# A change to a kernel

A Trainium2 kernel in Tile for eight cores. Each change is traced through the code before it is run; then its result is given, and at the end why.

## The inputs

From the reference program:

~~~python
D_MODEL = 1024
BATCH = 1
SEQ = 256
DEPTH = 2
N_META = 16
CHUNK = 64
Q_BLOCK = 128
FRONT_PAD = Q_BLOCK - N_META
EPS = 1e-6
NEG = -1e30
ROPE_THETA = 10000.0
GROUP_W = D_MODEL // 4
GLA_HEADS = 4
GLA_DK = GROUP_W // GLA_HEADS // 2
GLA_DV = GROUP_W // GLA_HEADS
GLA_GATE_RANK = 16
GLA_TAU = 16.0
RET_HEADS = 4
RET_DK = GROUP_W // RET_HEADS
RET_DV = GROUP_W // RET_HEADS
MLA_HEADS = 4
MLA_Q_RANK = 192
MLA_KV_RANK = 64
MLA_NOPE = 64
MLA_ROPE = 32
MLA_DV = GROUP_W // MLA_HEADS
DIFF_HEADS = 4
DIFF_DK = 32
DIFF_DV = GROUP_W // DIFF_HEADS
D_FF = 2816
N_EXPERTS = 8
TOP_K = 2
D_FF_EXPERT = 3584
N_DENSE = (DEPTH + 1) // 2
N_MOE = DEPTH // 2
D_IN = sum(SPLIT_SIZES)
kernel_name = "hybrid_parallel_heads_gla_ret_mla_diff_moe"
~~~

The reference program's inputs, by name, type and shape, before any split over the cores:

~~~text
x: bfloat16 [1, 256, 1024]
meta_tokens: bfloat16 [16, 1024]
attn_norm: bfloat16 [2, 1024]
w_in: bfloat16 [2, 1024, 2864]
gla_w_gate: bfloat16 [2, 16, 128]
gla_b_gate: bfloat16 [2, 128]
gla_norm: bfloat16 [2, 64]
ret_norm: bfloat16 [2, 64]
mla_q_norm: bfloat16 [2, 192]
mla_w_uq: bfloat16 [2, 192, 384]
mla_kv_norm: bfloat16 [2, 64]
mla_w_ukv: bfloat16 [2, 64, 512]
diff_lambda: bfloat16 [2, 4, 32]
diff_norm: bfloat16 [2, 64]
w_out: bfloat16 [2, 1024, 1024]
ffn_norm: bfloat16 [2, 1024]
ffn_w_gate: bfloat16 [1, 1024, 2816]
ffn_w_up: bfloat16 [1, 1024, 2816]
ffn_w_down: bfloat16 [1, 2816, 1024]
moe_router: bfloat16 [1, 1024, 8]
moe_w_gate: bfloat16 [1, 8, 1024, 3584]
moe_w_up: bfloat16 [1, 8, 1024, 3584]
moe_w_down: bfloat16 [1, 8, 3584, 1024]
final_norm: bfloat16 [1024]
~~~

## The kernel

This version passes the check below. Parts that the changes do not touch are left out, as marked.

~~~python
import math
import numpy as np
import ml_dtypes
from concourse import mybir, bass
F32, F16, BF = mybir.dt.float32, mybir.dt.float16, mybir.dt.bfloat16
ACT = mybir.ActivationFunctionType
ALU = mybir.AluOpType
AX = mybir.AxisListType
GROUPS = [list(range(8))]
ALL = ("core_a", "core_b", "hbm")
T, NX, NM = 272, 256, 16
CAP = 96
OFF = dict(gq=0, gk=128, gv=256, lr=512, gog=528, rq=784, rk=1040, rv=1296, rog=1552,
           cq=1808, ckv=2000, kpe=2064, dq=2096, dk=2352, dv=2608)
KB1, QB4, QB5, KB3, KB4, QB1, QB2, QB3, VB, NW = 0, 128, 256, 320, 448, 560, 688, 816, 944, 1136
# ... lines 16 to 75 left out
def kernel(tc, ins, outs):
# ... lines 77 to 90 left out
    with es:
# ... lines 92 to 96 left out
        WP = mx_es.enter_context(tc.tile_pool(name="wp", bufs=1))
        TP = mx_es.enter_context(tc.tile_pool(name="tp", bufs=1))
        def ps(shape, dt=F32, tag=None):
            if tag is None:
                tag, turn[0] = turn[0], 1 - turn[0]
            return PS[tag].tile(shape, dt, name="psb", tag="psb")
# ... lines 103 to 105 left out
        def warm(n, dep=None):
            w = ps([128, 512])
            if dep is not None:
# ... lines 109 to 113 left out
        zz = P.tile([128, 256], BF, name="zz")
        v.memset(zz[:], 0.0)
        xin = TP.tile([128, 2, 1024], BF, name="xin", tag="ta_")
        min_ = TP.tile([16, 1024], BF, name="min_", tag="mx")
        cb = P.tile([128, 640 + CAP], BF, name="cb")
        nrm = P.tile([32, 128], BF, name="nrm")
# ... lines 120 to 127 left out
        idb, on1k, bdg, on1 = cb[:, 0:128], cb[:, 128:256], cb[:, 256:384], cb[:, 384:512]
        idh = ch[:, 0:128]
        triu, iota = cb[:, 512:640], cb[:, 640:640 + CAP]
        rw = P.tile([128, 8, 8], BF, name="rw")
        def load_win(li, mid=None):
            w = WP.tile([128, 8, NW], BF, name="win", tag="win")
            src = ins["w_in"][li].rearrange("(k p) c -> p k c", p=128)
            eng = [sy, sy]
            n = [0]
            def ld(dst, col, width):
                eng[n[0] % 2].dma_start(out=w[:, :, dst:dst + width], in_=src[:, :, col])
                n[0] += 1
            def hd(name, width):
                return bass.ds(head * width + OFF[name], width)
            g.memset(w[:, :, QB2 + 64:QB2 + 96], 0.0)
            ld(QB4, slice(OFF["cq"], OFF["cq"] + 288), 288)
            ld(KB3 + 96, hd("gk", 32), 32)
            ld(KB1, hd("rk", 64), 64)
            ld(KB4 + 96, slice(OFF["lr"], OFF["lr"] + 16), 16)
            ld(KB1 + 64, hd("dk", 64), 64)
            if mid:
                mid()
# ... lines 150 to 161 stand in the diff
                cp(w[:, :, KB4 + 64 + a:KB4 + 64 + a + 16], w[:, :, KB3 + 64 + b:KB3 + 64 + b + 16])
            for a, b in ((0, 32), (32, 0)):
                cp(w[:, :, KB4 + a:KB4 + a + 32], w[:, :, KB1 + b:KB1 + b + 32])
        pin = tc.keep_in_program_order
        def prep_q(w, li):
            for a, b in ((0, 32), (32, 0)):
                pin(v.tensor_copy(w[:, :, QB2 + a:QB2 + a + 32], w[:, :, QB1 + b:QB1 + b + 32]))
        def prep_v(w, li):
            wv = w[:, :, VB + 64:VB + 128]
            wm = WP.tile([128, 8, 1], F32, name=f"wm{li}")
            pin(v.tensor_reduce(out=wm[:, :, 0], in_=wv, axis=AX.X, op=ALU.add))
            v.tensor_scalar(out=wm[:], in0=wm[:], scalar1=1 / 64, scalar2=None, op0=ALU.mult)
            pin(g.tensor_tensor(out=wv, in0=wv, in1=wm[:].to_broadcast([128, 8, 64]), op=ALU.subtract))
        def load_small(li, q):
            d = {"li": li}
            d["wg"] = WP.tile([128, 32], BF, name=f"wg{li}")
            d["sc"] = sc = WP.tile([128, 6], BF, name=f"sc{li}")
            d["uq"] = WP.tile([128, 2, 160], BF, name=f"uq{li}")
            d["ukv"] = WP.tile([64, 128], BF, name=f"ukv{li}")
            d["lv"] = WP.tile([128, 4, 32], BF, name=f"lv{li}")
# ... lines 182 to 207 left out
        def prep_lam(d):
            li = d["li"]
            lam_init = 0.8 - 0.6 * math.exp(-0.3 * li)
            lv = d["lv"]
            pr = TP.tile([128, 2, 32], F32, name="pr", tag="pr")
            pin(v.tensor_tensor(out=pr[:], in0=lv[:, 0:4:2, :], in1=lv[:, 1:4:2, :], op=ALU.mult))
            sm2 = TP.tile([128, 2], F32, name="sm2", tag="sm2")
            v.tensor_reduce(out=sm2[:], in_=pr[:], axis=AX.X, op=ALU.add)
            ee = TP.tile([128, 2], F32, name="ee", tag="ee")
            s.activation(ee[:], sm2[:], ACT.Exp)
            nl = WP.tile([128, 1], F32, name=f"nlam{li}")
            v.scalar_tensor_tensor(out=nl[:], in0=ee[:, 1:2], scalar=-lam_init, in1=ee[:, 0:1], op0=ALU.add, op1=ALU.subtract)
            d["nlam"] = nl
        cf = WP.tile([128, 1632], F16, name="cf")
        smk = WP.tile([128, 288], BF, name="smk")
        bq = P.tile([128, 128], F32, name="bq")
        def mid():
            sy.dma_start(out=cf[:, 800:1632], in_=d_f32[bass.ds(pid * 128, 128), 800:1632])
        def late():
# ... lines 227 to 233 stand in the diff
        epst = P.tile([128, 2], F32, name="epst")
        v.memset(epst[:, 0:1], 1e-6)
        v.memset(epst[:, 1:2], 192e-6)
        eps1, eps192 = epst[:, 0:1], epst[:, 1:2]
        def load_wout(li):
            wo = WP.tile([128, 4, 2, 128], BF, name=f"wo{li}")
            for t in range(4):
                sy.dma_start(out=wo[(t % 2) * 64:(t % 2) * 64 + 64, :, t // 2, :],
                             in_=ins["w_out"][li][t * 256:(t + 1) * 256, :].rearrange("(j p) c -> p j c", p=64))
            return wo
        wo, wo1 = load_wout(0), load_wout(1)
        fx = GU.tile([128, 8704], BF, name="fx", tag="fx")
# ... lines 246 to 255 left out
        gu = [GU.tile([128, 2, 8, 512], BF, name=f"gu{q}") for q in range(6)]
        def load_gu(q, gate=None, parts=(0, 1)):
            if q == 6 and len(gu) == 6:
                g6 = GU.tile([128, 8704], BF, name="g6", tag="fx")
                gu.append(g6[:, 0:8192].rearrange("p (a k c) -> p a k c", a=2, k=8))
            if gate is not None:
                for a in parts:
                    g.tensor_copy(gu[q][0:1, a, 0, 0:1], gate)
# ... lines 264 to 269 left out
        hg0 = TP.tile([128, 8, T], F16, name="hg", tag="hg")
        sq0 = TP.tile([128, 8, T], BF, name="sq", tag="sq")
        xo = TP.tile([128, 2, 128], BF, name="xo", tag="ta")
        mo_ = TP.tile([16, 128], BF, name="mo_", tag="tb")
# ... lines 274 to 278 left out
        gp0 = ps([128, 32], BF)
        pe.transpose(gp0[:], nrm[:], idb[0:32, 0:32])
        v.tensor_copy(gns[:].rearrange("p a k -> p (a k)"), gp0[:])
        for k in range(0, 8, 2):
            pt = ps([128, 2, T], BF)
# ... lines 284 to 292 left out
        prep_k(win)
# ... lines 294 to 297 left out
        def gained(h, gi, n, pool, perm=None):
            hg = pool.tile([128, 8, T], F16, name="hg", tag="hg")
            for k in range(8):
                o = hg[:, k, 0:n]
                if perm:
                    o = o.rearrange("p (f S t) -> p f S t", f=2, t=16)
                v.tensor_scalar(out=o, in0=perm(h[:, k, 0:n]) if perm else h[:, k, 0:n], scalar1=gns[:, gi, k:k + 1],
                                scalar2=None, op0=ALU.mult)
            return hg
        def squares(h, n, pool, perm=None):
            sq = pool.tile([128, 8, T], BF, name="sq", tag="sq")
            for c in range(4):
                if perm:
                    for k in (2 * c, 2 * c + 1):
                        o, a = sq[:, k, 0:n].rearrange("p (f S t) -> p f S t", f=2, t=16), perm(h[:, k, 0:n])
# ... lines 313 to 331 left out
        def allgather(src, shape, dt, name, tag, pool):
            every = pool.tile([128, 8] + shape, dt, name=name, tag=tag)
            pat = "R p a b -> S p R a b" if len(shape) == 2 else "R p a -> S p R a"
# ... lines 335 to 342 left out
        qs = WP.tile([128, 2, 144], BF, name="qs")
# ... lines 344 to 349 left out
        nxt = {}
# ... lines 351 to 359 left out
        def mixer(li, h, win, sp, wo, hname, htag, hpool):
            nq = 144 if li == 0 else 128
            man = contextlib.ExitStack()
            if li == 0:
                hg, sq = hg0, sq0
            else:
                sq = squares(h, T, TP)
                hg = gained(h, li, T, TP)
# ... lines 368 to 370 left out
            v.tensor_copy(hq[:, :, 0:128], hg[:, :, bass.ds(half * 128, 128)])
            if li == 0:
                v.tensor_copy(hq[:, :, 128:144], hg[:, :, 256:272])
                prep_small(sp)
            man.enter_context(tc.manual_schedule(engines={mybir.EngineType.PE, mybir.EngineType.DVE, mybir.EngineType.Activation}))
            sc = sp["sc"]
            gp = slice(96, 128)
            def t(shape, dt, name):
                return TP.tile(shape, dt, name=name, tag=name)
            def tt_(o, a, b, op=ALU.mult):
                v.tensor_tensor(out=o, in0=a, in1=b, op=op)
            def gt_(o, a, b, op=ALU.mult):
                g.tensor_tensor(out=o, in0=a, in1=b, op=op)
            def stt(o, a, sca, b):
                v.scalar_tensor_tensor(out=o, in0=a, scalar=sca, in1=b, op0=ALU.mult, op1=ALU.mult)
            def proj(p, off, m, q, ks=range(8)):
                for k in ks:
                    pe.matmul(p, win[:, k, off:off + m], hq[:, k, :] if q else hg[:, k, :], start=(k == 0), stop=(k == 7))
# ... lines 389 to 392 left out
            b3, ms = ps([128, T], tag=0), None
            b4, b1 = ps([128, T], tag=1), ps([128, T], tag=1)
            b78, vq9 = ps([128, 2, 256], tag=1), ps([128, 2, 256], tag=1)
            b7, b8, vq, b9 = b78[:, 0, :], b78[:, 1, :], vq9[:, 0, :], vq9[:, 1, :]
# ... lines 397 to 400 left out
            rs, rt, rq_ = t([128, T], F32, "rs"), t([128, 3], F32, "rt"), t([128, nq], F32, "rq_")
            lr, b3s = t([128, T], F16, "lr"), t([128, T], F32, "b3s")
            SKr, CKr = t([96, T], F32, "SKr"), t([64, T], F32, "CKr")
            CQr, SQr = t([64, nq], F32, "CQr"), t([64, nq], F32, "SQr")
            cs, crs = t([64, T], BF, "cs"), t([64, T], F32, "crs")
            b5s, b6s = t([128, nq], F32, "b5s"), t([64, nq], F32, "b6s")
            gm_, ga = t([128, T], F32, "gm_"), t([128, T], F32, "ga")
            tk1, tk2 = t([96, T], F32, "tk1"), t([96, T], F32, "tk2")
            km, qm = t([96, T], F16, "km"), t([96, nq], F16, "qm")
            ta, tb = t([96, nq], F32, "ta"), t([96, nq], F32, "tb")
# ... lines 411 to 420 stand in the diff
                rstd_from(ms[:, 0:T], rs[:], eps1)
                gt_(SKr[:], SK[0:96, :], rs[0:96, :])
                gt_(CKr[:], CK[0:64, :], rs[0:64, :])
            def p_b56():
                proj(b56[:, 0, 0:nq], QB4, 128, True)
                proj(b56[0:64, 1, 0:nq], QB5, 64, True)
# ... lines 427 to 440 stand in the diff
            def p_b3s():
                tt_(b3s[:], b3[:], rs[:])
                s.activation(cs[:], b3s[0:64, :], ACT.Square)
                gt_(tk1[64:96, :], b3s[64:96, :], CK[64:96, :])
                v.tensor_copy(rq_[:, 0:128], rs[:, bass.ds(half * 128, 128)])
                if li == 0:
                    v.tensor_copy(rq_[:, 128:144], rs[:, 256:272])
                gt_(CQr[:], CQ[0:64, 0:nq], rq_[0:64, :])
                gt_(SQr[:], SQ[0:64, 0:nq], rq_[0:64, :])
            def p_rt():
                for x_ in range(3):
                    mm = 128 if x_ < 2 else 16
                    pe.matmul(ms[0:mm, 272 + x_:273 + x_], rs[:, x_ * 128:x_ * 128 + mm], colk[:], start=True, stop=True)
                s.copy(rt[:, 0:2], ms[:, 272:274])
                s.copy(rt[0:16, 2:3], ms[0:16, 274:275])
            def p_cms():
                D["cms"] = cms = ps([128, T], tag=0)
                pe.matmul(cms[0:64, :], bdg[0:64, 0:64], cs[:], start=True, stop=True)
# ... lines 459 to 464 stand in the diff
                s.activation(ga[gp, :], z[gp, :], ACT.Abs, bias=sc[gp, 0:1])
            def p_ga2():
                s.activation(ga[gp, :], ga[gp, :], ACT.Exp, scale=-1.0)
                s.activation(ga[gp, :], ga[gp, :], ACT.Ln, bias=1.0)
            def p_gm():
                v.tensor_scalar(out=gm_[gp, :], in0=z[gp, :], scalar1=sc[gp, 0:1], scalar2=0.0, op0=ALU.add, op1=ALU.min)
            def p_qms():
                D["qms"] = qms = ps([128, T], tag=0)
                for i in range(2):
                    pe.matmul(qms[:, 0:nq], on1, qs[:, i, 0:nq], start=(i == 0), stop=(i == 1))
            def p_crs():
                rstd_from(D["cms"][0:64, :], crs[:], eps1[0:64])
            def p_qrs():
                D["qrs"] = qrs = t([128, nq], F32, "qrs")
                rstd_from(D["qms"][:, 0:nq], qrs[:], eps192)
            def p_scan():
                cm, cq = t([128, 273], F32, "cm"), t([128, 129], F32, "cq")
                v.tensor_tensor_scan(out=cm[gp, 257:273], data0=gm_[gp, 256:272], data1=ga[gp, 256:272], initial=0.0,
                                     op0=ALU.add, op1=ALU.subtract)
                v.tensor_copy(cm[gp, 0:1], cm[gp, 272:273])
                v.tensor_tensor_scan(out=cm[gp, 1:257], data0=gm_[gp, 0:256], data1=ga[gp, 0:256], initial=cm[gp, 272:273],
                                     op0=ALU.add, op1=ALU.subtract)
                v.tensor_copy(cq[gp, :], cm[gp, bass.ds(half * 128, 129)])
                rp, rn = t([128, 2], F32, "rp"), t([128, 2], F32, "rn")
                v.tensor_scalar(out=rp[gp, :], in0=cq[gp, 0:128:64], scalar1=1 / 16, scalar2=None, op0=ALU.mult)
                v.tensor_scalar(out=rn[gp, :], in0=cq[gp, 0:128:64], scalar1=-1 / 16, scalar2=None, op0=ALU.mult)
                D.update(cm=cm, cq=cq, rp=rp, rn=rn)
            def p_mx():
                D["mx"] = mx = t([128, 2, T], F32, "mx")
                for c in range(2):
                    v.tensor_scalar(out=mx[gp, c, :], in0=D["cm"][gp, 1:273], scalar1=D["cq"][gp, 64 * c + 64:64 * c + 65],
                                    scalar2=None, op0=ALU.max)
            def p_dec():
                cm, cq, mx, rp, rn = (D[x_] for x_ in ("cm", "cq", "mx", "rp", "rn"))
                D["kt"] = kt_ = t([128, 2, T], F32, "kt_")
                for c in range(2):
                    s.activation(mx[gp, c, :], mx[gp, c, :], ACT.Exp, scale=-1 / 16, bias=rp[gp, c:c + 1])
                    gt_(kt_[gp, c, :], b3s[gp, :], mx[gp, c, :])
                eq = t([128, nq], F32, "eq")
                for c in range(2):
                    s.activation(eq[gp, 64 * c:64 * c + 64], cq[gp, 1 + 64 * c:65 + 64 * c], ACT.Exp, scale=1 / 16, bias=rn[gp, c:c + 1])
                if li == 0:
                    s.activation(eq[gp, 128:144], cm[gp, 257:273], ACT.Exp, scale=1 / 16)
                    D["ekm"] = ekm = t([128, 16], F32, "ekm")
# ... lines 509 to 518 stand in the diff
            def p_qn():
                for i, b in enumerate((b5s, b6s)):
                    r = slice(0, 128 - 64 * i)
                    stt(qn[r, i, 0:nq], b[r, :], sc[r, 4 + i:5 + i], D["qrs"][r, :])
            def p_kn():
                D["kn"] = kn = ps([128, T], tag=1)
                pe.matmul(kn[0:64, :], sp["ukv"][:, 0:64], D["ckn"][:], start=True, stop=True)
                s.copy(km[0:64, :], kn[0:64, :])
                gt_(km[64:96, :], tk1[64:96, :], tk2[64:96, :], ALU.add)
            def p_vm():
                ckn = D["ckn"]
                vmp = ps([128, 3, 64], tag=0)
                for tt in range(2):
                    pe.matmul(vmp[:, tt, :], ckn[:, tt * 128:tt * 128 + 128], sp["ukv"][:, 64:128], start=True, stop=True)
                pe.matmul(vmp[0:16, 2, :], ckn[:, 256:272], sp["ukv"][:, 64:128], start=True, stop=True)
# ... lines 534 to 546 stand in the diff
            def p_kd():
                stt(kd[64:128, :], b1[64:128, :], 32 ** -0.5, rs[64:128, :])
            def p_qz():
                for m in range(2):
                    r = slice(64 + 32 * m, 96 + 32 * m)
                    tt_(qz[r, 1 + m, 0:nq], b7[r, 0:nq], rq_[r, :])
            def p_tk2():
                tt_(tk2[:], b4[0:96, :], SKr[:])
            def p_tk1():
                tt_(tk1[0:64, :], b1[0:64, :], CKr[:])
                gt_(rk[0:64, :], tk1[0:64, :], tk2[0:64, :], ALU.add)
            def p_rq():
                tt_(ta[0:64, :], b7[0:64, 0:nq], CQr[:])
                tt_(tb[0:64, :], b8[0:64, 0:nq], SQr[:])
# ... lines 561 to 567 stand in the diff
                else:
                    pe.matmul(sS[0:nr, 0:ncol], qz[:, m, qsl], kd[:, ksl], start=False, stop=True)
            def s_max(m, si):
                nr, ncol = segs[si][0:2]
                D["nm", m, si] = nm = t([128, 1], F32, f"nm{si}{m}")
                v.tensor_reduce(out=nm[0:nr], in_=D["S", m, si][0:nr, 0:ncol], axis=AX.X, op=ALU.max, negate=True)
            def s_exp(m, si):
                nr, ncol = segs[si][0:2]
                pr, sm = t([128, ncol], F16, f"pr{si}{m}"), t([128, 1], F32, f"sm{si}{m}")
                s.activation(pr[0:nr, :], D["S", m, si][0:nr, 0:ncol], ACT.Exp, bias=D["nm", m, si][0:nr], accum_out=sm[0:nr])
                D["p", m, si] = pr, sm
            def s_scale(m, si):
                nr = segs[si][0]
                pr, sm = D["p", m, si]
                v.reciprocal(out=sm[0:nr], in_=sm[0:nr])
                dg = t([128, 128], F16, f"dg{si}{m}")
                if m == 2:
                    v.tensor_scalar(out=dg[0:nr, 0:nr], in0=idh[0:nr, 0:nr], scalar1=sm[0:nr], scalar2=sp["nlam"][0:nr],
# ... lines 586 to 588 left out
                D["w", m, si] = pr, dg
            def d_(f, ms_=(1, 2)):
                for si in S2:
                    for m in ms_:
                        f(m, si)
            def weights(ms_):
                o = 0 if ms_[0] == 0 else 1
                wT = t([128, 2, 128], F16, f"wT{o}")
                for si in S2:
                    prs = [D["w", m, si] for m in ms_]
                    if si == 0:
# ... lines 600 to 612 left out
            def av(o_, m, va, c):
                r, wT = slice(64 * m, 64 * m + 64), D["wT", m]
                pe.matmul(o_[r, 0:nq], va[:, 2, c], wTm[:, m, 0:nq], start=True, stop=False)
                for tt in range(2):
                    pe.matmul(o_[r, 0:128], va[:, tt, c], wT[:, tt, :], start=False, stop=(tt == 1))
            def p_vs():
                for x_ in range(3):
                    p_ = D["vp"][:, x_, :] if x_ < 2 else vq[0:16, :]
                    n_ = 128 if x_ < 2 else 16
                    s.mul(vs[0:n_, x_, :], p_[:, 0:192], rt[0:n_, x_:x_ + 1])
            def decayed(kind):
                D["sT", kind] = sT = ps([128, 400], tag=0)
                if kind == 0:
                    kt_, qt = D["kt"], D["qt"]
                    for c in range(2):
                        for tt in range(2):
                            pe.matmul(sT[:, tt * 128 + c * 64:tt * 128 + c * 64 + 64], kt_[gp, c, tt * 128:tt * 128 + 128],
                                      qt[gp, c * 64:c * 64 + 64], start=True, stop=True, tile_position=(96, 0))
                        pe.matmul(sT[0:16, 256 + c * 64:320 + c * 64], kt_[gp, c, 256:272], qt[gp, c * 64:c * 64 + 64],
                                  start=True, stop=True, tile_position=(96, 0))
                    if li == 0:
                        pe.matmul(sT[0:16, 384:400], D["ekm"][gp, :], qt[gp, 128:144], start=True, stop=True, tile_position=(96, 0))
                else:
                    for tt in range(2):
                        pe.matmul(sT[:, tt * 128:tt * 128 + 128], rk[:, tt * 128:tt * 128 + 128], rq[:, 0:128], start=True, stop=True)
                    pe.matmul(sT[0:16, 256:256 + nq], rk[:, 256:272], rq[:, 0:nq], start=True, stop=True)
            def decay(kind):
                M, sT, pt = (GM, DT)[kind], D["sT", kind], ptk[kind]
                tt_(pt[:, 0:256], sT[:, 0:256], M[:, 0:256])
                tt_(pt[0:16, 256:256 + nq], sT[0:16, 256:256 + nq], M[0:16, 256:256 + nq])
            gg = t([128, nq], F32, "gg")
            def p_og():
                D["og"] = og = t([128, nq], F32, "og")
                tt_(og[:], b9[:, 0:nq], rq_[:])
                g.tensor_scalar(out=gg[:], in0=og[:], scalar1=-80.0, scalar2=None, op0=ALU.max)
            def p_gg():
                s.activation(gg[:], gg[:], ACT.Exp, scale=-1.0)
                s.activation(gg[:], gg[:], ACT.Ln, bias=1.0)
                s.activation(gg[:], gg[:], ACT.Exp, scale=-1.0)
            def p_gg2():
# ... lines 653 to 659 stand in the diff
                    pt = ptk[kind]
                    r = slice(64 * kind, 64 * kind + 64)
# ... lines 662 to 672 stand in the diff
                tt_(osend[:, 0, :], gg[:], ors[:])
            def p_o2():
                D["o2"] = o2 = ps([128, T], tag=1)
                av(o2, 1, vs, slice(128, 192))
                s.activation(dsq[rd, :], o2[rd, 0:nq], ACT.Square)
            def p_dms():
                D["dms"] = dms = ps([128, T], tag=1)
                pe.matmul(dms[rd, 0:nq], bdg[rd, rd], dsq[rd, :], start=True, stop=True)
            def p_drs():
                drs = t([128, nq], F32, "qt")
                rstd_from(D["dms"][rd, 0:nq], drs[rd, :], eps1[rd])
                stt(osend[rd, 1, :], D["o2"][rd, 0:nq], sc[rd, 2:3], drs[rd, :])
            def p_o3():
# ... lines 686 to 807 stand in the diff
            warm(3, osend[:, 0, 0:128])
            oall = allgather(osend[:], [2, nq], F16, f"oall{li}", "ta_", TP)
            dl = ps([128, T])
            for i in range(8):
                jj, t2 = i // 2, i % 2
                pe.matmul(dl[:, 0:256], wo[:, jj, t2, :], oall[:, 2 * jj:2 * jj + 2, t2, 0:128], start=(i == 0), stop=(i == 7))
            parts = [(dl[:, 0:256], slice(0, 256))]
            if li == 0:
# ... lines 816 to 823 left out
        def ffn0(h):
# ... lines 825 to 827 left out
            hg = gained(h, 2, T, TP)
# ... lines 829 to 832 left out
            for k in range(8):
                for b in range(3):
                    m = 128 if b < 2 else 96
                    for p_, w_ in zip(pgu[b], (fg, fu)):
                        pe.matmul(p_[0:m, :], w_[:, k, b * 128:b * 128 + m], hg[:, k, :], start=(k == 0), stop=(k == 7))
# ... lines 838 to 864 left out
            with tc.collective(replica_groups=GROUPS, shared_outs=[fr[:]], sems=1) as cc:
                (recv,) = cc.sems
                inc = cc.remote_dma_broadcast_einops(fr[:], fs[:], remote_sem=recv, rearrange="R p S f -> S p R f")
                cc.wait_inc(recv, inc, acquire=[fr[:]])
            pr = ps([128, T])
            for r in range(8):
                pe.matmul(pr[:], idh, fr[:, r, :], start=(r == 0), stop=(r == 7))
            h = publish([(pr[:], slice(0, T))], T, "h2", "h0", TP)
# ... lines 873 to 878 stand in the diff
        prep_q(nxt["win"], 1)
        prep_v(nxt["win"], 1)
        prep_small(nxt["sp"])
        prep_lam(nxt["sp"])
        h2 = ffn0(h1)
        load_gu(1, h2[0:1, 0, 0:1], (1,))
        h3 = mixer(1, h2, nxt["win"], nxt["sp"], wo1, "h3", "h3", P)
        load_gu(5, h3[0:1, 0, 0:1])
# ... lines 887 to 889 left out
        M = es.enter_context(tc.tile_pool(name="m", bufs=1, reuse_waits="tile"))
        wd = []
        for q in range(7):
            w_ = DP.tile([128, 4, 1024], BF, name=f"wd{q}")
            sy.dma_start(out=w_[:], in_=wds[:, q * 4:q * 4 + 4, :])
            wd.append(w_)
        hg = gained(h3, 3, NX, M, lambda a: a.rearrange("p (S f t) -> p f S t", f=2, t=16))
        sq = squares(h3, NX, M, lambda a: a.rearrange("p (S f t) -> p f S t", f=2, t=16))
        lg, tp, mst = ps([128, 2, 8]), [ps([128, 1024], F16) for _ in range(2)], ps([128, 2])
        tok = lambda a, tt: a[:, tt * 128:tt * 128 + 128]
        for tt in range(2):
            for k in range(8):
                pe.matmul(lg[:, tt, :], tok(hg[:, k, 0:NX], tt), rw[:, k, :], start=(k == 0), stop=(k == 7))
        for tt in range(2):
            for k in range(8):
                pe.transpose(tp[tt][:, k * 128:k * 128 + 128], tok(hg[:, k, 0:NX], tt), idh)
        for tt in range(2):
            for k in range(8):
                pe.matmul(mst[:, tt:tt + 1], tok(sq[:, k, 0:NX], tt), on1k[:, 0:1], start=(k == 0), stop=(k == 7))
# ... lines 909 to 912 left out
        for tt in range(2):
            v.tensor_scalar(out=lgs[:, tt, :], in0=lg[:, tt, :], scalar1=rt[:, tt:tt + 1], scalar2=None, op0=ALU.mult)
        for tt in range(2):
            s.mul(hnT[:, tt, :], tp[tt][:], rt[:, tt:tt + 1])
        m8 = M.tile([128, 2, 8], F32, name="m8")
        for tt in range(2):
            v.max(m8[:, tt, :], lgs[:, tt, :])
# ... lines 920 to 923 left out
        mkb = M.tile([128, 2], BF, name="mkb")
# ... lines 925 to 947 left out
        fnb = M.tile([128, 256], BF, name="fnb")
# ... lines 949 to 951 left out
        def expert_pass(n):
# ... lines 953 to 955 left out
            for tt in range(2):
                v.tensor_scalar(out=oh[:, tt, :], in0=iota, scalar1=pz[:, tt:tt + 1], scalar2=mk[:, tt, :],
                                op0=ALU.is_equal, op1=ALU.mult)
            xg = M.tile([128, 8, CAP], F16, name="xg", tag="xg")
            for a in range(2):
                gp_ = ps([128, 4, CAP])
                for k in range(4):
                    c = (a * 4 + k) * 128
                    for tt in range(2):
                        pe.matmul(gp_[:, k, :], hnT[:, tt, c:c + 128], oh[:, tt, :], start=(tt == 0), stop=(tt == 1))
# ... lines 966 to 970 left out
            for tt in range(2):
                pe.transpose(op_[:, tt, :], oh[:, tt, :], idh)
            oT = M.tile([CAP, 2, 128], F16, name="oT", tag="oT")
            v.tensor_copy(oT[:], op_[:])
            hid = M.tile([128, 28, CAP], BF, name="hid", tag="hidm")
# ... lines 976 to 994 left out
            for c in range(2):
                for tt in range(2):
                    cp_ = ps([128, 512])
                    pe.matmul(cp_[:], oT[:, tt, :], ys[:, c, :], start=True, stop=True)
                    m_ = mo[:, tt, c * 512:c * 512 + 512]
                    if n:
                        v.scalar_tensor_tensor(out=m_, in0=cp_[:], scalar=gt[:, tt, :], in1=m_, op0=ALU.mult, op1=ALU.add)
                    elif tt:
                        v.tensor_scalar(out=m_, in0=cp_[:], scalar1=gt[:, tt, :], scalar2=None, op0=ALU.mult)
                    else:
                        s.mul(m_, cp_[:], gt[:, tt, :])
# ... lines 1006 to 1010 left out
        mr = M.tile([128, 2, 1024], F16, name="mr", tag="hg")
        with tc.collective(replica_groups=GROUPS, shared_outs=[mr[:]], sems=1) as cc:
            (recv,) = cc.sems
            inc = cc.remote_dma_broadcast_einops(mr[:], mo[:], remote_sem=recv, rearrange="R (S t) f n -> S (R t) f n")
# ... lines 1015 to 1025 left out
        fsq = M.tile([128, 256], BF, name="fsq", tag="hidm")
# ... lines 1027 to 1032 left out
        fo = M.tile([128, 256], BF, name="fo")
        v.scalar_tensor_tensor(out=fo[:], in0=fin[:], scalar=frs[:], in1=fnb[:], op0=ALU.mult, op1=ALU.mult)
        fa = M.tile([128, 8, 256], BF, name="fa", tag="sq")
        with tc.collective(replica_groups=GROUPS, shared_outs=[fa[:]], sems=1) as cc:
            (recv,) = cc.sems
            inc = cc.remote_dma_broadcast_einops(fa[:], fo[:], remote_sem=recv, repeat="R p n -> S p R n")
# ... lines 1039 to 1042 left out
~~~

## The check

Each version is built for the chip and then run in the instruction-level simulator with its race detector on. The run must end, and the outputs must be finite and agree with the reference within bounds. A version can fail by a data race, a semaphore race, a deadlock, NaN or inf, wrong values, a read of memory that it has not written, or a refusal by the build. The simulator fills memory that was never written with NaN and refuses most reads of bytes that still belong to an earlier tile. Tile gives a tile its slot at its first write; tiles of one tag take their slots in the order in which the code first writes them, while other ready work may be reordered; a deadlock over slots is found when the kernel is built.

## Change 1, to the kernel above

~~~diff
--- before.py
+++ after.py
@@ -150,12 +150,16 @@
             ld(QB1, hd("rq", 64), 64)
             ld(QB1 + 64, hd("dq", 64), 64)
             ld(QB2 + 96, hd("gq", 32), 32)
-            ld(VB + 64, hd("rv", 64), 64)
-            ld(VB, hd("gv", 64), 64)
-            ld(VB + 128, hd("dv", 64), 64)
-            ld(QB3, hd("gog", 64), 64)
-            ld(QB3 + 64, hd("rog", 64), 64)
-            return w
+            def more(gate=None):
+                if gate is not None:
+                    for c in (VB, QB3, VB + 64, VB + 128, QB3 + 64):
+                        g.tensor_copy(w[0:1, 0, c:c + 1], gate)
+                ld(VB + 64, hd("rv", 64), 64)
+                ld(VB, hd("gv", 64), 64)
+                ld(VB + 128, hd("dv", 64), 64)
+                ld(QB3, hd("gog", 64), 64)
+                ld(QB3 + 64, hd("rog", 64), 64)
+            return w, more
         def prep_k(w):
             cp = v.tensor_copy
             for a, b in ((0, 16), (16, 0)):
@@ -227,7 +231,8 @@
             sy.dma_start(out=cf[:, 0:800], in_=d_f32[bass.ds(pid * 128, 128), 0:800])
             sy.dma_start(out=smk[:], in_=d_sm[bass.ds(pid * 128, 128), :])
         sp = load_small(0, g)
-        win = load_win(0, mid)
+        win, more = load_win(0, mid)
+        more()
         late()
         DT, GM = cf[:, 0:400], cf[:, 400:800]
         CK, SK, CQ, SQ = cf[:, 800:1072], cf[:, 1072:1344], cf[:, 1344:1488], cf[:, 1488:1632]
@@ -411,10 +416,6 @@
             rk, rq = kd, qz[:, 0, :]
             msc = 96 ** -0.5
             D = {}
-            def p_k():
-                for k in range(8):
-                    for b, off, m in ((b3, KB3, 128), (b4, KB4, 112), (b1, KB1, 128)):
-                        proj(b[0:m, :], off, m, False, (k,))
             def p_ms():
                 for k in range(8):
                     pe.matmul(ms[:, 0:T], on1k, sq[:, k, 0:T], start=(k == 0), stop=(k == 7))
@@ -427,14 +428,15 @@
             def p_b78():
                 proj(b78[:, 0, 0:nq], QB1, 128, True)
                 proj(b78[:, 1, 0:nq], QB2, 128, True)
-            def p_v():
-                D["vp"] = vp = ps([128, 2, 256], tag=0)
+            def p_vq():
                 for k in range(8):
                     pe.matmul(vq[0:16, 0:192], hg[:, k, 256:272], win[:, k, VB:VB + 192], start=(k == 0), stop=(k == 7))
-                for tt in range(2):
-                    for k in range(8):
-                        pe.matmul(vp[:, tt, 0:192], hg[:, k, tt * 128:tt * 128 + 128], win[:, k, VB:VB + 192],
-                                  start=(k == 0), stop=(k == 7))
+            def p_vp(tt):
+                if tt == 0:
+                    D["vp"] = ps([128, 2, 256], tag=1)
+                for k in range(8):
+                    pe.matmul(D["vp"][:, tt, 0:192], hg[:, k, tt * 128:tt * 128 + 128], win[:, k, VB:VB + 192],
+                              start=(k == 0), stop=(k == 7))
             def p_lr():
                 tt_(lr[96:112, :], b4[96:112, :], rs[96:112, :])
                 pe.matmul(z[gp, :], sp["wg"][96:112, :], lr[96:112, :], start=True, stop=True, tile_position=(96, 96))
@@ -459,6 +461,7 @@
             def p_b56s():
                 tt_(b5s[:], b5[:, 0:nq], rq_[:])
                 tt_(b6s[:], b6[0:64, 0:nq], rq_[0:64, :])
+            def p_qs():
                 s.activation(qs[:, 0, 0:nq], b5s[:], ACT.Square)
                 s.activation(qs[0:64, 1, 0:nq], b6s[:], ACT.Square)
             def p_ga():
@@ -509,10 +512,10 @@
                     s.activation(ekm[gp, :], cm[gp, 257:273], ACT.Exp, scale=-1 / 16)
                     gt_(ekm[gp, :], ekm[gp, :], b3s[gp, 256:272])
                 D["qt"] = qt = t([128, nq], F32, "qt")
-                stt(qt[gp, :], D["qg"][gp, :], 32 ** -0.5, eq[gp, :])
+                gt_(qt[gp, :], D["qg"][gp, :], eq[gp, :])
             def p_qg():
-                D["qg"] = qg = t([128, nq], F32, "og")
-                tt_(qg[gp, :], b8[gp, 0:nq], rq_[gp, :])
+                D["qg"] = qg = t([128, nq], F32, "qg")
+                stt(qg[gp, :], b8[gp, 0:nq], 32 ** -0.5, rq_[gp, :])
             def p_ckn():
                 D["ckn"] = ckn = t([64, T], F16, "ckn")
                 stt(ckn[:], b3s[0:64, :], sc[0:64, 3:4], crs[:])
@@ -534,13 +537,16 @@
                 s.copy(vm[:, 0:2, :], vmp[:, 0:2, :])
                 s.copy(vm[0:16, 2, :], vmp[0:16, 2, :])
             def p_qab():
-                qab = ps([128, 2, 256], tag=1)
+                qab = ps([128, 2, 256], tag=0)
                 qa, qb = qab[:, 0, :], qab[:, 1, :]
                 for i in range(2):
                     pe.matmul(qa[0:96, 0:nq], sp["uq"][:, i, 0:96], qn[:, i, 0:nq], start=(i == 0), stop=(i == 1))
                 for i in range(2):
                     pe.matmul(qb[0:96, 0:nq], sp["uq"][:, i, 64:160], qn[:, i, 0:nq], start=(i == 0), stop=(i == 1))
                 s.mul(qm[0:64, :], qa[0:64, 0:nq], msc)
+                D["qab"] = qa, qb
+            def p_qm():
+                qa, qb = D["qab"]
                 stt(ta[64:96, :], qa[64:96, 0:nq], msc, CQ[64:96, 0:nq])
                 stt(tb[64:96, :], qb[64:96, 0:nq], msc, SQ[64:96, 0:nq])
                 gt_(qm[64:96, :], ta[64:96, :], tb[64:96, :], ALU.add)
@@ -561,7 +567,13 @@
                 gt_(rq[0:64, 0:nq], ta[0:64, :], tb[0:64, :], ALU.add)
             def s_mm(m, si):
                 nr, ncol, qsl, ksl, msk = segs[si]
-                D["S", m, si] = sS = ps([128, T], tag=0)
+                if si and m:
+                    if m == 1:
+                        D["Sx"] = ps([128, 2, 16], tag=0)
+                    sS = D["Sx"][:, m - 1, :]
+                else:
+                    sS = ps([128, T], tag=0)
+                D["S", m, si] = sS
                 pe.matmul(sS[0:nr, 0:ncol], idb[:, 0:nr], msk, start=True, stop=False)
                 if m == 0:
                     pe.matmul(sS[0:nr, 0:ncol], qm[:, qsl], km[:, ksl], start=False, stop=True)
@@ -653,7 +665,7 @@
                 stt(gg[:], D["og"][:], sc[:, 1:2], gg[:])
             osend = t([128, 2, nq], F16, f"osend{li}")
             rd = slice(64, 128)
-            osq, dsq = t([128, nq], BF, "osq"), t([128, nq], BF, "dsq")
+            dsq = t([128, nq], BF, "dsq")
             def p_o1():
                 o1 = ps([128, T], tag=1)
                 for kind in range(2):
@@ -662,11 +674,12 @@
                     pe.matmul(o1[r, 0:nq], vs[:, 2, r], pt[:, 256:256 + nq], start=True, stop=False)
                     for tt in range(2):
                         pe.matmul(o1[r, 0:128], vs[:, tt, r], pt[:, tt * 128:tt * 128 + 128], start=False, stop=(tt == 1))
+                D["osq"] = osq = t([128, nq], BF, "cs")
                 s.activation(osq[:], o1[:, 0:nq], ACT.Square)
                 tt_(gg[:], gg[:], o1[:, 0:nq])
             def p_oms():
                 D["oms"] = oms = ps([128, T], tag=1)
-                pe.matmul(oms[:, 0:nq], bdg, osq[:], start=True, stop=True)
+                pe.matmul(oms[:, 0:nq], bdg, D["osq"][:], start=True, stop=True)
             def p_ors():
                 ors = t([128, nq], F32, "ga")
                 rstd_from(D["oms"][:, 0:nq], ors[:], eps1)
@@ -686,122 +699,89 @@
                 o3 = ps([128, T], tag=1)
                 av(o3, 0, vm, slice(0, 64))
                 s.copy(osend[0:64, 1, :], o3[0:64, 0:nq])
+            proj(b3[:], KB3, 128, False)
+            p_ms()
+            proj(b4[0:112, :], KB4, 112, False)
+            p_b56()
+            p_lr()
+            p_b3s()
+            p_cms()
+            p_ga()
+            p_b56s()
+            proj(b1[:], KB1, 128, False)
+            p_ga2()
+            p_qs()
+            p_gm()
+            p_rt()
+            p_qms()
+            p_tk2()
             if li == 0:
-                proj(b3[:], KB3, 128, False)
-                p_ms()
-                proj(b4[0:112, :], KB4, 112, False)
-                p_b56()
-                p_lr()
-                p_b3s()
-                p_rt()
-                p_cms()
-                p_b56s()
-                p_ga()
-                p_ga2()
-                p_gm()
-                p_qms()
-                proj(b1[:], KB1, 128, False)
-                p_crs()
-                p_qrs()
-                p_scan()
-                prep_q(win, li)
-                p_b78()
-                prep_lam(sp)
                 ho_ = ps([128, T], BF, tag=0)
                 for tt in range(2):
                     pe.transpose(ho_[:, tt * 128:tt * 128 + 128], xo[:, tt, :], idb)
                 pe.transpose(ho_[:, 256:272], mo_[:], idb[0:16, 0:16])
+                prep_q(win, li)
+            p_b78()
+            p_crs()
+            p_qrs()
+            p_scan()
+            if li == 0:
+                prep_v(win, li)
+            p_mx()
+            p_qg()
+            p_dec()
+            if li == 0:
                 s.copy(hO[:], ho_[:])
-                p_mx()
-                p_ckn()
-                p_kd()
-                p_tk2()
-                p_kn()
-                p_qz()
-                d_(s_mm)
-                p_qg()
-                p_dec()
-                p_qn()
-                d_(s_max)
-                d_(s_exp)
-                p_qab()
-                p_tk1()
-                prep_v(win, li)
-                p_vm()
-                d_(s_mm, (0,))
-                d_(s_scale)
-                p_v()
-                p_rq()
-                d_(s_max, (0,))
-                d_(s_exp, (0,))
-                decayed(0)
-                p_vs()
+            if li:
                 proj(b9[:, 0:nq], QB3, 128, True)
-                nxt["win"] = load_win(1)
+                p_vq()
+            p_kd()
+            p_qz()
+            d_(s_mm)
+            if li:
+                p_vp(0)
+            p_ckn()
+            p_tk1()
+            p_kn()
+            p_qn()
+            p_qab()
+            d_(s_max)
+            p_qm()
+            d_(s_exp)
+            decayed(0)
+            if li == 0:
+                prep_lam(sp)
+                p_vq()
+                p_vp(0)
+            p_vp(1)
+            if li == 0:
+                proj(b9[:, 0:nq], QB3, 128, True)
+                nxt["win"], nxt["more"] = load_win(1)
                 nxt["sp"] = load_small(1, sy)
                 sy.dma_start(out=rw[:], in_=ins["moe_router"][0].rearrange("(k p) e -> p k e", p=128))
                 sy.dma_start(out=bq[:], in_=d_id[:, :])
-                decay(0)
-                decayed(1)
-                weights((1, 2))
-                p_og()
-                d_(s_scale, (0,))
-            else:
-                p_k()
-                p_ms()
-                p_b56()
-                p_b78()
-                p_lr()
-                p_b3s()
-                p_rt()
-                proj(b9[:, 0:nq], QB3, 128, True)
-                p_cms()
-                p_ga()
-                p_b56s()
-                p_kd()
-                p_ga2()
-                p_qz()
-                d_(s_mm)
-                p_qms()
-                p_gm()
-                d_(s_max)
-                d_(s_exp)
-                p_crs()
-                p_qrs()
-                p_scan()
-                p_v()
-                d_(s_scale)
-                p_mx()
-                p_qg()
-                p_ckn()
-                p_tk2()
-                p_kn()
-                p_qn()
-                p_qab()
-                p_tk1()
-                p_dec()
-                weights((1, 2))
-                p_vm()
-                p_vs()
-                d_(s_mm, (0,))
-                p_og()
-                p_rq()
-                d_(s_max, (0,))
-                d_(s_exp, (0,))
-                decayed(0)
-                decayed(1)
-                d_(s_scale, (0,))
-                decay(0)
+            d_(s_scale)
+            d_(s_mm, (0,))
+            decay(0)
+            p_vs()
+            d_(s_max, (0,))
+            d_(s_exp, (0,))
+            p_og()
+            p_rq()
+            weights((1, 2))
+            decayed(1)
+            p_vm()
             p_gg()
             decay(1)
+            d_(s_scale, (0,))
             p_gg2()
+            p_o1()
+            p_oms()
             p_o2()
-            p_o1()
             weights((0,))
             p_dms()
-            p_oms()
+            p_ors()
             p_drs()
-            p_ors()
             p_o3()
             man.close()
             man.enter_context(tc.manual_schedule(engines={mybir.EngineType.PE}))
@@ -873,6 +853,7 @@
             man.close()
             return h
         h1 = mixer(0, None, win, sp, wo, "h1", "h0", TP)
+        nxt["more"](h1[0:1, 0, 0:1])
         load_gu(0, h1[0:1, 0, 0:1])
         load_gu(1, h1[0:1, 0, 0:1], (0,))
         prep_k(nxt["win"])
~~~

### Trace

1. Hunks in order.
 - `load_win` returns `(w, more)`. The five loads of columns VB, VB+64, VB+128, QB3, QB3+64 move into `more(gate)`, with optional GpSimd one-element writes.
 - The first call runs `more()` at once, before `late()`.
 - `p_k` goes. `p_v` splits into `p_vq` (vq9) and `p_vp(tt)`, whose `vp` moves from PSUM tag 0 to tag 1.
 - `p_qs` splits from `p_b56s`.
 - `qt` is now made on GpSimd. `qg` moves from SBUF tag "og" to "qg", with 32 ** -0.5 folded into it.
 - `qab` moves to PSUM tag 0 and its DVE tail becomes `p_qm`.
 - `s_mm` packs the m=1,2 scores of segment 1 into one bank, `Sx`.
 - `osq` takes SBUF tag "cs".
 - One shared order replaces the two layer orders.
 - `nxt["more"](h1[0:1, 0, 0:1])` follows the first mixer.

2. Weights: do all columns arrive before a reader? For layer 0, `more()` runs before any use. For layer 1, the five gate columns 944, 688, 1008, 1072, 752 each fall inside one load: VB 944–1007, QB3 688–751, VB+64 1008–1071, VB+128 1072–1135, QB3+64 752–815. Every gate element is thus overwritten by a later load, a WAW that Tile orders. `prep_v(nxt["win"], 1)` reads 1008–1071 after the `more` line in code. The gate is an SBUF element of h1, legal for GpSimd. The printed callers of `load_win` both unpack two values.

3. Does load_win(1) come too early for the single "win" slot? Layer 0's readers of the old tile are the proj calls, `p_vq`, `p_vp(0)`, `p_vp(1)` and `proj(b9[:, 0:nq], QB3, 128, True)`. The last of them stands directly above `nxt["win"], nxt["more"] = load_win(1)`. The new memset waits only on earlier code.

4. PSUM tag 1, where the pool depth line is left out. The four tiles b4, b1, b78, vq9 were together live in the passing layer 1 code, which wrote all four before `p_tk2` and `p_rq`, so at least four slots exist.
 - Layer 1 now: b4, b1, b78, vq9 (b9), then vp. b4's readers are `p_lr` and `p_tk2`, both earlier, so vp makes the live set b1, b78, vq9, vp.
 - kn comes next. b1's PSUM readers are `p_kd` and `tt_(tk1[0:64, :], b1[0:64, :], CKr[:])`, both before `p_kn()`. Four are live again.
 - Layer 0: kn precedes vq9. By `p_vq`, b4, b1 and kn are finished, leaving b78, vq9, vp.
 - Tail: b78 ends at `p_rq`, vp at `p_vs`, vq9 at `p_og` and `p_vs`. At `weights((0,))`, oms and o2 are live; dms makes three, and o3 comes after `p_drs`. The bank of the weights transpose is in unprinted lines; even one more tile there fits.

5. PSUM tag 0, taking four slots.
 - cms follows `p_b3s`, b3's last reader. qms follows `p_b56s`, `p_gm` and `p_rt`.
 - Layer 0 then writes ho_, S10, S20, Sx, qab. cms ends at `p_crs`, qms at `p_qrs`, and ho_ at `s.copy(hO[:], ho_[:])`, all before `d_(s_mm)`. So S10, S20, Sx, qab are exactly four.
 - Next is sT in `decayed(0)`. `d_(s_max)`, `p_qm()` and `d_(s_exp)` stand earlier and release all four.
 - `d_(s_mm, (0,))` adds two to sT: three. Then `decay(0)` and `s_exp` release them before `decayed(1)` and vmp.
 With PE, DVE and Activation kept in program order, each slot wait looks only backward, so no cycle closes.

6. Can `Sx` corrupt its two score groups? For si=1, m=1 the mask matmul uses start=True, and the score matmul follows with stop=True. Only then does m=2 start in columns 16–31. By the Trainium skill's PSUM page, a starting matmul clears status bits over the bank but keeps data, so the finished columns 0–15 survive. The loop `for si` outer, `for m` inner creates Sx at m=1 before m=2. The segs table is unprinted; the 16-query tail in layer 0 and `sT[0:16, 384:400]` agree with 16 columns. For m=0 the test `si and m` is false and a full tile is used. Reads by DVE and ScalarE of that bank are ordered by Tile's bank tracking.

7. The same question for vp: `p_vp(0)` completes eight matmuls before `p_vp(1)` starts in the other half. b9 and vq share vq9 but also run one complete group after the other, in either layer's order. Both pairs are sound on the same bits-not-data ground.

8. Names and reads in the new order.
 - `D["qg"]` is set by `p_qg` before `p_dec`. `cm`, `cq`, `mx`, `rp`, `rn` come from `p_scan` and `p_mx`, both earlier.
 - `D["qt"]`, `D["kt"]` and `ekm` precede `decayed(0)`.
 - `D["qab"]` is set in `p_qab`, before `p_qm`, and qm is complete before `s_mm` with m=0.
 - `crs` precedes `p_ckn`, which precedes `p_kn`. `tk2` is written by `p_tk2` and `tk1` by `p_b3s` and `p_tk1`, ahead of `km[64:96, :]`.
 - `qs` is squared in `p_qs`, ahead of `p_qms`. `rt` and all of vp and vq precede `p_vs`.
 - `sp["nlam"]`: `prep_lam(sp)` in layer 0 now sits after `decayed(0)` but before `d_(s_scale)`; layer 1's runs before the mixer.
 - `prep_v(win, li)` precedes `p_vq` and `p_vp`.

9. Does `s_mm` read kd[0:64] before `p_tk1` fills it? `rk, rq = kd, qz[:, 0, :]` makes them one buffer, and m=1,2 contract all 128 partitions. `s_mm` precedes `p_tk1` here, and also did in the layer 0 order that the diff removes, so those bytes already hold finite data under the unprinted setup. A read of memory never written would have failed the version that passed. The later GpSimd write to rk is a tracked WAR.

10. Operand legality and value. `gt_(qt[gp, :], D["qg"][gp, :], eq[gp, :])` has three SBUF operands on partitions 96–127, so the PSUM ban on GpSimd is not touched. `stt(qg[gp, :], b8[gp, 0:nq], 32 ** -0.5, rq_[gp, :])` has one PSUM input. The product b8 · rq_ · scale · eq is unchanged.

11. SBUF tags. qg costs 144 × 4 = 576 bytes per partition; dropping tag "osq" returns 288, and "cs" already holds 272 × 2 = 544. Growth is 288 bytes, and the total cannot be formed from printed lines. For "cs", osq is first written after the cms matmul has read cs; layer 1's cs follows layer 0's `p_oms`. `drs` reuses "qt" after `decayed(0)`, and `ors` reuses "ga" after the scans.

12. Tail order: `p_gg2` precedes `p_o1`, which multiplies gg; `decay(1)` and `p_vs` precede it too. `weights((1,2))` precedes `p_o2`. `d_(s_scale, (0,))` precedes `weights((0,))`, and that plus `p_vm` precede `p_o3`. All parts of osend are written before `warm` and the allgather.

13. Weighing. The riskiest new access is the full use of four slots in each tag: kn in layer 1 is closed by `p_tk1()` directly above `p_kn()`, and qab in layer 0 by the `hO` copy above `d_(s_mm)`. The residue is unprinted: the segs width, the weights banks, and 288 bytes of space. No fault was met, so the forecast is a pass.

Verdict before the run: it passes the check (chance of passing: 82 in 100).

### Result

The version passed the check.

## Why change 1 passed

A near version deadlocked:

~~~text
concourse.bass_interp.DeadlockException: Deadlock detected!
Tile win_583 (needed by I-584, InstMemset from kernel.py::142) is waiting for a slot of tag 'win' (without tag= or offset=, a tile's tag is its name) of pool 'wp' (bufs=1); all of that tag's slots are held by win_157.
Tile psb_504 (needed by I-505, InstMatmult from kernel.py::543) is waiting for a slot of tag 'psb' (without tag= or offset=, a tile's tag is its name) of pool 'ps0' (bufs=4); all of that tag's slots are held by psb_420, psb_483, psb_486, psb_489.
If the tiles on a line above must be live at the same time, raise bufs= for their tag or give some of them another tag.
[cut]
~~~

From that version to this one:

~~~diff
--- before.py
+++ after.py
@@ -666,5 +666,5 @@
             osend = t([128, 2, nq], F16, f"osend{li}")
             rd = slice(64, 128)
-            osq, dsq = t([128, nq], BF, "cs"), t([128, nq], BF, "dsq")
+            dsq = t([128, nq], BF, "dsq")
             def p_o1():
                 o1 = ps([128, T], tag=1)
@@ -675,9 +675,10 @@
                     for tt in range(2):
                         pe.matmul(o1[r, 0:128], vs[:, tt, r], pt[:, tt * 128:tt * 128 + 128], start=False, stop=(tt == 1))
+                D["osq"] = osq = t([128, nq], BF, "cs")
                 s.activation(osq[:], o1[:, 0:nq], ACT.Square)
                 tt_(gg[:], gg[:], o1[:, 0:nq])
             def p_oms():
                 D["oms"] = oms = ps([128, T], tag=1)
-                pe.matmul(oms[:, 0:nq], bdg, osq[:], start=True, stop=True)
+                pe.matmul(oms[:, 0:nq], bdg, D["osq"][:], start=True, stop=True)
             def p_ors():
                 ors = t([128, nq], F32, "ga")
@@ -730,4 +731,6 @@
             p_qg()
             p_dec()
+            if li == 0:
+                s.copy(hO[:], ho_[:])
             if li:
                 proj(b9[:, 0:nq], QB3, 128, True)
@@ -749,5 +752,4 @@
             if li == 0:
                 prep_lam(sp)
-                s.copy(hO[:], ho_[:])
                 p_vq()
                 p_vp(0)
~~~

The tightest place is PSUM tag 0 in layer 0. The code asks there for `ho_`, two full score tiles (m = 1, 2 of segment 0), `Sx`, then `qab`: five tiles, and the message gives pool `ps0` `bufs=4`.

The line that keeps it right is `s.copy(hO[:], ho_[:])` after `p_dec()`. It frees `ho_` before `d_(s_mm)`, so `qab` is the fourth live tile.

The near version put that copy after `prep_lam(sp)`, behind `p_qab()` and `d_(s_exp)`. Its message has `psb_504` waiting at line 543, which by the hunk headers is the first matmul of `p_qab`, while `psb_420`, `psb_483`, `psb_486` and `psb_489` hold every slot. The readers of `cms` and `qms` stand earlier, so by write order these are `ho_`, the two score tiles and `Sx`. The `osq` lines also differ, but in both versions that tile is first written in `p_o1`, and the message names no slot of tag "cs".

Activation runs in program order. `s.mul(qm[0:64, :], qa[0:64, 0:nq], msc)` needs `qab` and stands ahead of both `s_exp`, which frees the scores, and the copy. PE, waiting for `qab`, cannot move on, and the cycle closes. The `win_583` wait follows, since the old `win` tile's later readers sit behind that matmul.

The rule comes from the code and the message: where engines run in program order, the last read that frees a slot must not stand, on its own engine, behind work that needs the tile waiting for that slot. Before the change the copy stood ahead of `d_(s_mm)` and `qab` was in tag 1.

On a chip. No chip run of this version is shown, and a pass in the simulator leaves that open.

The trace in hindsight. Step 5 decided it: "S10, S20, Sx, qab are exactly four", with `ho_` freed before `d_(s_mm)`; step 13 names the same line.

Step 2 is false in "QB3 688–751" and in "752": the constants give QB3 = 816, so the ranges are 816–879 and 880–943, and 688 is QB2. Each gate element still falls inside a later load, so its conclusion stands. Step 3's list of readers leaves out `prep_k`, `prep_q` and `prep_v`, which also read the old `win` tile; all stand earlier, so its conclusion stands too.

The near message settles step 5's four slots for `ps0`. The pass settles for this build the doubts over bank depth, the 288 bytes and the segment widths. Steps 4, 6, 9 and 11 rested partly on left-out lines: tag 1's depth, `segs`, the setup of `kd`, the SBUF total.

To carry over. When a reorder or a tag move adds a tile to a PSUM tag inside a manually ordered section, list the live tiles at each new write and check that some tile's last read stands earlier on its own engine, ahead of anything needing the new tile.
